# A change to a kernel

A Trainium2 kernel in raw Bass. Each change is traced through the code before it is run; then its result is given, and at the end why.

## The inputs

From the reference program:

~~~python
D_MODEL = 2048
BATCH = 1
SEQ = 256
DEPTH = 1
MEM_LEN = 256
EPS = 1e-6
SGU_HEADS = 8
SGU_DIM = 128
SGU_CHUNK = 128
SGU_WIDTH = SGU_HEADS * SGU_DIM
DIFF_HEADS = 8
DIFF_QK_DIM = 64
DIFF_V_DIM = 128
DIFF_WIDTH = DIFF_HEADS * DIFF_V_DIM
DIFF_QK_WIDTH = DIFF_HEADS * 2 * DIFF_QK_DIM
Q_BLOCK = 128
MIX_WIDTH = SGU_WIDTH + DIFF_WIDTH
IN_WIDTH = 2 * SGU_WIDTH + 2 * DIFF_QK_WIDTH + DIFF_WIDTH
REL_BUCKETS = 32
REL_MAX_DIST = 128
CROSS_HEADS = 4
CROSS_HEAD_DIM = D_MODEL // CROSS_HEADS
PEER_HEADS = 8
PEER_NKEYS = 128
PEER_N_EXPERTS = PEER_NKEYS * PEER_NKEYS
PEER_QDIM = 256
PEER_HALF = PEER_QDIM // 2
PEER_TOPK = 16
PEER_CHUNK = 128
kernel_name = "hybrid_sgu_diffattn_peer_layer"
~~~

The reference program's inputs, by name, type and shape:

~~~text
x: float32 [1, 256, 2048]
mem: float32 [1, 256, 2048]
norm_mix_g: float32 [1, 2048]
w_in: float32 [1, 2048, 5120]
sgu_norm_g: float32 [1, 8, 128]
sgu_w: float32 [1, 8, 128, 128]
sgu_b: float32 [1, 8, 128]
q_norm_g: float32 [1, 64]
k_norm_g: float32 [1, 64]
lambda_q1: float32 [1, 64]
lambda_k1: float32 [1, 64]
lambda_q2: float32 [1, 64]
lambda_k2: float32 [1, 64]
diff_subln_g: float32 [1, 128]
rel_bias: float32 [32, 8]
w_out: float32 [1, 2048, 2048]
norm_cross_g: float32 [1, 2048]
norm_mem_g: float32 [1, 2048]
w_cq: float32 [1, 2048, 2048]
w_ckv: float32 [1, 2048, 4096]
cq_norm_g: float32 [1, 512]
ck_norm_g: float32 [1, 512]
w_co: float32 [1, 2048, 2048]
norm_ffn_g: float32 [1, 2048]
peer_wq: float32 [1, 2048, 2048]
peer_keys: float32 [1, 8, 2, 128, 128]
peer_u: float32 [1, 16384, 2048]
peer_v: float32 [1, 16384, 2048]
~~~

## The kernel

This version passes the check below. Parts that the changes do not touch are left out, as marked.

~~~python
from contextlib import ExitStack
import concourse.bass as bass
from concourse import mybir
ALU = mybir.AluOpType
ACT = mybir.ActivationFunctionType
AX = mybir.AxisListType
F32 = mybir.dt.float32
F32R = mybir.dt.float32r
U32 = mybir.dt.uint32
ds = bass.ds
P = 128
D = 2048
KC = D // P
TT = 2
TOK = TT * P
# ... lines 16 to 21 left out
LEAD = 3
# ... lines 23 to 27 left out
PH, NK, TOPK = 8, 128, 16
HALF = NK // 2
# ... lines 30 to 32 left out
BLK = KC
N_IN, N_CKV, N_OUT, N_CQ, N_CO, N_PQ = 10, 8, 4, 4, 4, 4
# ... lines 35 to 39 left out
U_PQ = U_CO + N_CO * BLK
U_U = [U_PQ + N_PQ * BLK, 0]
U_V = [U_U[0] + HALF * 4, 0]
U_U[1] = U_V[0] + HALF * 4
U_V[1] = U_U[1] + HALF * 4
U_END = U_V[1] + HALF * 4
# ... lines 46 to 51 stand in the diff
ZU, ZV, ZQ, ZK, ZVD = 0, 1024, 2048, 3072, 4096
MEM = 18432
SG, WS = 22528, 23552
KV = 18432
H = 26624
BI = 30720
# ... lines 58 to 67 left out
W = 16384
R = G + HALF // 2 * TOK
SPITCH = 384
def at_least(eng, sem, value):
    if not isinstance(value, int) or value > 0:
        eng.wait_ge(sem, value)
class Steps:
    def __init__(self, eng, sem):
        self.eng, self.sem, self.n = eng, sem, 0
# ... lines 77 to 87 left out
def hybrid_layer(nc, x, mem, w_in, w_ckv, w_out, w_cq, w_co, peer_wq, peer_u, peer_v, peer_keys, mix_g, mem_g,
                 cross_g, ffn_g, sgu_g, sgu_w, sgu_b, q_g, k_g, lambdas, subln_g, rel_bias, bucket_of, cq_g, ck_g, out):
    ctx = ExitStack()
    with ctx:
        def sb(name, shape, dt=F32):
            return ctx.enter_context(nc.sbuf_tensor(name, shape, dt))
        def sem(name):
            return ctx.enter_context(nc.semaphore(name))
        with nc.sbuf_tensor("m_hi", [P, KC, TOK], F32R) as m_hi, nc.sbuf_tensor("m_lo", [P, KC, TOK], F32R) as m_lo:
            pass
        arena = sb("arena", [P, 32768])
# ... lines 99 to 109 stand in the diff
        w_lo = sb("w_lo", [P, SLOTS, SUB], F32R)
        a_hi = sb("a_hi", [P, KC, TOK], F32R)
        a_lo = sb("a_lo", [P, KC, TOK], F32R)
        ident = sb("ident", [P, P])
        iota = sb("iota", [P, NK])
        gains = sb("gains", [P, 5, KC])
# ... lines 116 to 124 left out
        def ar(col, *dims):
# ... lines 126 to 128 left out
            v = arena[:, col:col + n]
# ... lines 130 to 143 left out
        keysT, pq, sc = ar(KEYS, 2 * PH, NK), ar(PQ, TT, D), ar(PQ, TT, 2 * PH, NK)
# ... lines 145 to 149 left out
        def mix_chunks(a, i):
            return a[:].rearrange("p (s h) t -> p s h t", s=2)[:, :, ds(i, 1), :].rearrange("p s o t -> p s (o t)")
        def pk(col, m):
            return arena[:, PK + col + P * m:PK + col + P * (m + 1)]
# ... lines 154 to 157 left out
        qk_st = wk[:, 0:512].rearrange("p (a b) -> p a b", a=4)
# ... lines 159 to 171 left out
        ps = [ctx.enter_context(nc.psum_tensor(f"ps{i}", [P, 512], F32)) for i in range(8)]
# ... lines 173 to 175 left out
        used = sem("used")
# ... lines 177 to 185 left out
        gain_in, mem_in, small_in = sem("gain_in"), sem("mem_in"), sem("small_in")
# ... lines 187 to 194 left out
        qk_scaled, qk_turned, qk_ready = sem("qk_scaled"), sem("qk_turned"), sem("qk_ready")
# ... lines 196 to 199 left out
        kc_ready, x_rms = sem("kc_ready"), sem("x_rms")
        x_score, x_max, x_prob, x_rsum = sem("x_score"), sem("x_max"), sem("x_prob"), sem("x_rsum")
        x_pT, x_pT_out, x_o, x_o_out = sem("x_pT"), sem("x_pT_out"), sem("x_o"), sem("x_o_out")
        xn_ready = sem("xn_ready")
        keys_in, h_saved = sem("keys_in"), sem("h_saved")
        sc_ps, sc_out = sem("sc_ps"), sem("sc_out")
# ... lines 206 to 215 stand in the diff
        block = ctx.enter_context(nc.Block())
        @block.sync
        def _(sp):
            def tile(u, src, row):
                s = (u // 2) % SLOTS
                if u >= 2 * SLOTS:
                    sp.wait_ge(lo_done, u - 2 * SLOTS + 2)
                sp.dma_start(raw[:, s], src[row].rearrange("p (a n) -> p a n", a=2)).then_inc(raw_in[s], 16)
            def tiles(u0, src, row0, count):
                with sp.Fori(0, count // SLOTS) as i:
                    for s in range(SLOTS):
# ... lines 227 to 236 stand in the diff
            for col, g in enumerate((mem_g, cross_g, ffn_g)):
                sp.dma_start(gains[:, col + 1, :], g).then_inc(small_in, 16)
            sp.dma_start(gains[:, 4, 0:4], cq_g).then_inc(small_in, 16)
            sp.dma_start(gains[:, 4, 4:8], ck_g).then_inc(small_in, 16)
            sp.dma_start(sgb[:], sgu_b).then_inc(small_in, 16)
            for c in range(2):
                sp.dma_start(qkg[64 * c:64 * c + 64, 0:1], q_g).then_inc(small_in, 16)
                sp.dma_start(qkg[64 * c:64 * c + 64, 1:2], k_g).then_inc(small_in, 16)
            sp.dma_start(subg[:], subln_g.partition_broadcast(P)).then_inc(small_in, 16)
            sp.dma_start(lamv, lambdas.partition_broadcast(P)).then_inc(small_in, 16)
            sp.dma_start(sgg, sgu_g.partition_broadcast(P)).then_inc(small_in, 16)
            sp.dma_start(wst, sgu_w).then_inc(small_in, 16)
            sp.dma_start(memr, mem_t).then_inc(mem_in, 16)
# ... lines 250 to 252 left out
            sp.wait_ge(logit_ready, 2 * DIFF_H)
            sp.dma_start(keysT, peer_keys).then_inc(keys_in, 16)
# ... lines 255 to 257 left out
            for half in range(2):
                tiles(U_U[half], peer_u, half * HALF * 2, HALF * 2)
                tiles(U_V[half], peer_v, half * HALF * 2, HALF * 2)
        @block.gpsimd
        def _(pool):
            g = Steps(pool, pool_step)
            g.run(pool.memset(ident[:], 0.0))
            pool.affine_select(out=ident[:], in_=ident[:], compare_op=ALU.not_equal, fill=1.0, base=0,
                               pattern=[[-1, P]], channel_multiplier=1).then_inc(consts, 1)
            pool.iota(iota[:], pattern=[[1, NK]], base=0, channel_multiplier=0,
# ... lines 268 to 281 left out
            pool.affine_select(out=bias, in_=bias, compare_op=ALU.is_ge, fill=NEG, base=P,
                               pattern=[[0, DIFF_H], [-1, TOK]], channel_multiplier=1).then_inc(masked, 1)
            pool.wait_ge(sgu_out, 1)
            with pool.Fori(0, DIFF_H) as i:
                pool.wait_ge(qk_turned, i + 1)
                pool.tensor_copy(u_st, z[:, :, ds(i * P + ZU, P)]).then_inc(u_staged, 1)
# ... lines 288 to 294 stand in the diff
                    s, m = n // 2, n % 2
                    pool.wait_ge(acc_out, half * 8 + n + 1)
                    pool.dma_start(out_t[:, m, s * NB:(s + 1) * NB], res[:, m, s * NB:(s + 1) * NB]).then_inc(stored, 16)
                pool.wait_ge(stored, 128 * (half + 1))
        @block.scalar
        def _(act):
            st_ = Steps(act, act_step)
            def hi(u):
                act.wait_ge(raw_in[u % 8 // 2], 16 * (u // 8 + 1))
                at_least(act, used, u - 3)
                act.activation(w_hi[:, u % 4], raw[:, u % 8 // 2, u % 2], ACT.Copy).then_inc(hi_done, 1)
            def hi_loop(i, per, u0, r):
                s = (r % 8) // 2
                act.wait_ge(raw_in[s], i * (2 * per) + 16 * ((u0 + r) // 8 + 1))
                act.wait_ge(used, i * per + (u0 + r - 3))
                act.activation(w_hi[:, r % 4], raw[:, s, r % 2], ACT.Copy).then_inc(hi_done, 1)
            def copy_block(u_end, parity, dst, scale, func=ACT.Copy):
                act.wait_ge(used, u_end)
# ... lines 313 to 315 left out
            def turn_part(t, j, bank, gain, dst=a_hi):
                act.wait_ge(turned[t], j + 1)
                if gain is None:
                    ins = act.activation(dst[:, 2 * j:2 * j + 2, :], ps[bank][:].rearrange("p (a b) -> p a b", a=2), ACT.Copy)
                else:
                    for kk in range(2):
                        k = 2 * j + kk
                        ins = act.activation(dst[:, k, :], ps[bank][:, kk * TOK:(kk + 1) * TOK], ACT.Copy,
                                             scale=gains[:, gain, k:k + 1])
                ins.then_inc(turn_hi[t], 1)
            def turn_whole(t, j, bank, dst, gain):
                act.wait_ge(turned[t], j + 1)
                for kk in range(2):
                    ins = act.activation(dst(kk), ps[bank][:, kk * TOK:(kk + 1) * TOK], ACT.Copy, scale=gain(kk))
                ins.then_inc(turn_out[t], 1)
            def square(n, m, src, junk_):
                st_.run(act.activation(junk_, src[:, m], ACT.Square, accum_out=ss[:, 2 * n + m:2 * n + m + 1]))
# ... lines 333 to 344 stand in the diff
                    if b == 0 and r % 2 == 0 and 2 <= r <= 10:
                        turn_part("x", r // 2 + 2, 4 + (r // 2 + 2) % 4, 0)
                    if b == 0 and r in (11, 13):
                        if r == 11:
                            for s in range(SLOTS):
                                act.wait_ge(x_in[s], 16)
# ... lines 351 to 353 left out
                    if b == 1 and r == 2:
                        act.wait_ge(small_in, 16 * SMALLS)
                        act.wait_ge(toep_ps, 1)
                        act.activation(toep, ps[7][0:8, 0:SPITCH], ACT.Copy).then_inc(toep_sb, 1)
# ... lines 358 to 376 left out
                    act.wait_ge(rstds, 1)
                copy_block(U_IN + (b + 1) * BLK, b % 2, lambda m: z[:, m, b * NB:(b + 1) * NB], lambda m: rs[:, m:m + 1],
                           ACT.Gelu if b < 4 else ACT.Copy)
            act_n0 = st_.n
            def head(i, odd):
                h = i * 2 + odd
# ... lines 383 to 397 stand in the diff
                            for c in range(2):
                                ins = act.activation(logit[:, qt, c, 0:kn], logit[:, qt, c, 0:kn], ACT.Exp,
# ... lines 400 to 409 stand in the diff
                                                   accum_out=sm[:, 1, 8 + m:9 + m]))
                        act.activation(sm[:, 1, 8:10], sm[:, 1, 8:10], ACT.Sqrt, bias=eps[:, 0:1],
                                       scale=1.0 / DIFF_V).then_inc(o_rms, 1)
                    if r == 15:
                        act.wait_ge(turned["mix"], h + 1)
                        act.activation(mix_chunks(a_hi, h), ps[7][:].rearrange("p (a b) -> p a b", a=2),
                                       ACT.Copy).then_inc(turn_hi["mix"], 1)
                copy_block(i * (2 * BLK) + (U_CKV + (odd + 1) * BLK), odd, lambda m: kv[:, m, ds(h * NB, NB)],
                           lambda m: rs[:, 2 + m:3 + m])
            with act.Fori(0, DIFF_H // 2) as i:
# ... lines 420 to 422 left out
            def cross(h, r):
                if r == 1:
                    for g in range(2):
                        turn_whole("cq", 2 * h + g, 4 + g, lambda kk: qT[h % 2][:, 2 * g + kk],
                                   lambda kk: gains[:, 4, 2 * g + kk:2 * g + kk + 1])
# ... lines 428 to 440 left out
                if r == 7:
                    act.wait_ge(x_pT, h + 1)
                    act.activation(cpT[:, h % 2], ps[7][:].rearrange("p (n q) -> p n q", q=P), ACT.Copy).then_inc(x_pT_out, 1)
# ... lines 444 to 446 left out
            for b in range(N_OUT):
                for r in range(BLK):
                    hi(U_OUT + b * BLK + r + LEAD)
# ... lines 450 to 455 left out
                    if b == 2 and r % 2:
                        j = r // 2
                        turn_whole("ck", j, 4 + j % 2, lambda kk: kT[:, 2 * j + kk],
                                   lambda kk: gains[:, 4, 4 + (2 * j + kk) % CH:5 + (2 * j + kk) % CH])
            for b in range(N_CQ):
                for r in range(BLK):
                    hi(U_CQ + b * BLK + r + LEAD)
# ... lines 463 to 475 left out
            for b in range(N_CO):
                for r in range(BLK):
                    hi(U_CO + b * BLK + r + LEAD)
# ... lines 479 to 482 left out
            def peer_queries(b, r):
# ... lines 484 to 486 left out
                if r == 5:
                    for m in range(TT):
                        act.wait_ge(sc_ps, 2 * b + m + 1)
                        act.activation(sc[:, m, 4 * b:4 * b + 4], ps[4 + m][:].rearrange("p (a k) -> p a k", k=NK),
                                       ACT.Copy).then_inc(sc_out, 1)
            for b in range(N_PQ):
                for r in range(BLK):
                    hi(U_PQ + b * BLK + r + LEAD)
# ... lines 495 to 505 left out
                        turn_part("h2n", r // 2, 6 + r // 2 % 2, 3)
                if b == 0:
                    act.wait_ge(rstds, 4)
                copy_block(U_PQ + (b + 1) * BLK, b % 2, lambda m: pq[:, m, b * NB:(b + 1) * NB], lambda m: rs[:, 6 + m:7 + m])
            def activations(i, half, it0, tokens, after=None):
                def gelu(jl):
                    act.wait_ge(used, i * 8 + (U_U[half] + 8 * it0 + 4 * (jl + 1)))
# ... lines 513 to 520 stand in the diff
                        hi(U_U[half] + 8 * (it0 + i) + r + LEAD)
                    else:
                        hi_loop(i, 8, U_U[half] + 8 * it0, r + LEAD)
                    if after:
# ... lines 525 to 537 stand in the diff
                if r == 1:
                    for m in range(TT):
                        act.wait_ge(gate_in, m + 1)
                        act.activation(pk_gate(m), pk_gate(m), ACT.Exp).then_inc(gate_exp, 1)
            for half in range(2):
                if half == 0:
                    activations(0, 0, 0, 0, after=lambda r: peer_queries(N_PQ - 1, r))
                    with act.Fori(1, PLAIN - 1) as i:
# ... lines 546 to 557 stand in the diff
                        hi_loop(i, 8, U_V[half], r + LEAD)
                        if r == 1:
                            act.wait_ge(coef, i * 2 + (half * HALF + 2))
                            act.wait_ge(used, i * 8 + U_V[half])
                            act.activation(c_hi[:, 1], arena[:, ds(i * (2 * TOK) + (G + TOK), TOK)], ACT.Copy).then_inc(coef_hi, 1)
                        if r == 5:
                            act.wait_ge(coef, i * 2 + (half * HALF + 3))
                            act.wait_ge(used, i * 8 + (U_V[half] + 4))
                            act.activation(c_hi[:, 0], arena[:, ds(i * (2 * TOK) + (G + 2 * TOK), TOK)], ACT.Copy).then_inc(coef_hi, 1)
                for r in range(8):
                    u = U_V[half] + 8 * (ITS - 1) + r + LEAD
                    if u < U_END:
                        hi(u)
                    if r == 1:
                        coefficient_hi(half, HALF - 1, 1)
        @block.vector
        def _(dve):
            st_ = Steps(dve, dve_step)
            TTT, TS, STT = dve.tensor_tensor, dve.tensor_scalar, dve.scalar_tensor_tensor
            def lo(u):
                if u < U_END:
                    dve.wait_ge(hi_done, u + 1)
                    TTT(w_lo[:, u % 4], raw[:, u % 8 // 2, u % 2], w_hi[:, u % 4].bitcast(F32), ALU.subtract).then_inc(lo_done, 1)
            def lo_loop(i, per, u0, r):
                dve.wait_ge(hi_done, i * per + (u0 + r + 1))
                TTT(w_lo[:, r % 4], raw[:, (r % 8) // 2, r % 2], w_hi[:, r % 4].bitcast(F32), ALU.subtract).then_inc(lo_done, 1)
            def turn_rest(t, j, bank, gain, dhi=a_hi, dlo=a_lo):
                dve.wait_ge(turn_hi[t], j + 1)
                src = ps[bank][:]
                if gain is None:
                    ins = TTT(dlo[:, 2 * j:2 * j + 2, :], src.rearrange("p (a b) -> p a b", a=2),
                              dhi[:, 2 * j:2 * j + 2, :].bitcast(F32), ALU.subtract)
                else:
                    for kk in range(2):
                        k = 2 * j + kk
                        ins = STT(dlo[:, k, :], src[:, kk * TOK:(kk + 1) * TOK], gains[:, gain, k:k + 1],
                                  dhi[:, k, :].bitcast(F32), ALU.mult, ALU.subtract)
                ins.then_inc(turn_out[t], 1)
            def reciprocal_rms(n):
                dve.wait_ge(sums, n + 1)
# ... lines 598 to 607 stand in the diff
                rows = sq[:, 1024 * m:1024 * (m + 1)]
                if n < 2:
                    st_.run(TTT(rows, src[:, m], src[:, m], ALU.mult))
                else:
                    ins = dve.tensor_reduce(out_[:, m], rows.rearrange("p (g c) -> p g c", c=width), AX.X, ALU.add)
                    if m == 0:
# ... lines 614 to 616 left out
            for b in range(N_IN):
                for r in range(BLK):
                    lo(U_IN + b * BLK + r + LEAD)
# ... lines 620 to 627 left out
                    if b == 3 and r == 11:
# ... lines 629 to 631 left out
                        st_.run(TS(subg[:], subg[:], 1.0 - LAM_INIT, None, ALU.mult))
# ... lines 633 to 665 left out
                    if b == 9 and r == 5:
                        dve.wait_ge(lam_exp, 1)
                        st_.run(TS(lam[:, 5:6], lam[:, 3:4], LAM_INIT, None, ALU.subtract))
                        st_.run(TTT(lam[:, 4:5], lam[:, 5:6], lam[:, 2:3], ALU.subtract))
            n0 = st_.n
            def head(i, odd):
                h = i * 2 + odd
                st_.n = i * 20 + (10 * odd + n0)
                for t in range(2):
                    src = z[:, :, ds(h * P + (ZQ + 1024 * t), P)].rearrange("p m (c d) -> p m c d", c=2)
                    ins = TTT(qk_st[:, 2 * t:2 * t + 2, :].rearrange("p m (c d) -> p m c d", c=2), src,
                              stg[:, :, ds(h * 2 + 16 * t, 2)].unsqueeze(3).to_broadcast([P, TT, 2, DIFF_D]), ALU.mult)
# ... lines 678 to 684 stand in the diff
                            st_.run(STT(logit[:, qt, :, 0:kn], ps[5 + qt][:, 0:2 * kn].rearrange("p (c k) -> p c k", c=2),
                                        DIFF_D ** -0.5, bias[:, ds(h, 1), TOK - kn:TOK].to_broadcast([P, 2, kn]),
# ... lines 687 to 693 stand in the diff
                            dve.wait_ge(prob_ready, i * 4 + (2 * odd + qt + 1))
                            st_.run(dve.reciprocal(s_, s_))
                            st_.done(TTT(s_[:, 1:2], s_[:, 1:2], lam[:, 4:5], ALU.mult))
# ... lines 697 to 703 stand in the diff
                        TTT(o_st, o_st, subg[:].unsqueeze(1).to_broadcast([P, TT, DIFF_V]), ALU.mult).then_inc(o_ready, 1)
                    if r == 15:
                        dve.wait_ge(turn_hi["mix"], h + 1)
                        TTT(mix_chunks(a_lo, h), ps[7][:].rearrange("p (a b) -> p a b", a=2), mix_chunks(a_hi, h).bitcast(F32),
                            ALU.subtract).then_inc(turn_out["mix"], 1)
            dve.wait_ge(evac, N_IN)
            dve.wait_ge(masked, 2)
            with dve.Fori(0, DIFF_H // 2) as i:
# ... lines 712 to 714 left out
            def add_block(u_end, b):
                dve.wait_ge(used, u_end)
# ... lines 717 to 720 left out
            def cross(h, r):
                n = slice(2 * h, 2 * h + 2)
                if r == 4:
                    dve.wait_ge(x_rms, h + 1)
                    st_.run(dve.reciprocal(sm[:, 2, n], sm[:, 2, n]))
                    st_.run(TS(sm[:, 2, n], sm[:, 2, n], CROSS_D ** -0.5, None, ALU.mult))
# ... lines 727 to 729 left out
                if r == 9:
# ... lines 731 to 733 left out
                    for qt in range(TT):
                        ins = TS(oc[:, qt, h * CROSS_D:(h + 1) * CROSS_D], ps[4 + qt][:], sm[:, 1, 2 * h + qt:2 * h + qt + 1],
# ... lines 736 to 740 left out
            for b in range(N_OUT):
                for r in range(BLK):
                    lo(U_OUT + b * BLK + r + LEAD)
# ... lines 744 to 765 left out
            for b in range(N_CQ):
                for r in range(BLK):
                    lo(U_CQ + b * BLK + r + LEAD)
# ... lines 769 to 775 left out
            for b in range(N_CO):
                for r in range(BLK):
                    lo(U_CO + b * BLK + r + LEAD)
# ... lines 779 to 806 left out
            for b in range(N_PQ):
                for r in range(BLK):
                    lo(U_PQ + b * BLK + r + LEAD)
                    if b == 0:
# ... lines 811 to 815 left out
                        if r in (14, 15):
                            m = r - 14
                            TS(xn[:, m], xh[:, m], rs[:, 6 + m:7 + m], None, ALU.mult).then_inc(xn_ready, 1)
# ... lines 819 to 824 left out
            last_plain = U_U[0] + 8 * (PLAIN - 1)
            nxt, debt = [U_U[0]], [0]
            def stream_to(u):
                while nxt[0] <= u:
                    lo(nxt[0] + LEAD)
# ... lines 830 to 836 left out
            for b in (2, 3):
                for n in range(8):
                    pick_keys(b, n)
                    beside((2 - n % 2 + 1) * 2 * NK, 6 - 2 * (n % 2))
            for m in range(TT):
# ... lines 842 to 857 left out
                st_.done(TS(pk(2048, m).bitcast(U32), pos, 4, None, ALU.logical_shift_right))
                st_.run(TS(pk(2304, m).bitcast(U32), pos, 15, None, ALU.bitwise_and))
                for c in range(2):
                    st_.run(dve.tensor_copy(pk(2560, m), pk(2048 + 256 * c, m).bitcast(U32)))
                    place = pk(2560, m).rearrange("p (h k) -> p h k", h=PH)
                    st_.run(TTT(eq, iota[:, 0:TOPK].unsqueeze(1).unsqueeze(1).to_broadcast(shape),
                                place.unsqueeze(3).to_broadcast(shape), ALU.is_equal))
# ... lines 865 to 871 left out
                TTT(gate, top, top[:, :, 0:1].to_broadcast([P, PH, TOPK]), ALU.subtract).then_inc(gate_in, 1)
            stream_to(last_plain + 1)
            for m in range(TT):
                gate = pk_gate(m).rearrange("p (h k) -> p h k", h=PH)
                dve.wait_ge(gate_exp, m + 1)
                st_.run(dve.tensor_reduce(sm[:, m, 0:PH], gate, AX.X, ALU.add))
# ... lines 878 to 893 stand in the diff
                v = acts[:, ds(j, 1), :]
                TTT(v, v, gates_by_key[:, ds(j, 1), :], ALU.mult).then_inc(coef, 1)
            def remainder(half, j, parity):
                dve.wait_ge(coef_hi, j + (half * HALF + 1))
                TTT(c_lo[:, parity:parity + 1], acts[:, ds(j, 1), :], c_hi[:, parity:parity + 1].bitcast(F32),
                    ALU.subtract).then_inc(coef_ready, 1)
            def add_sums(half, n):
# ... lines 901 to 903 left out
                dve.wait_ge(used, U_V[half] + 4 * (HALF - 1) + s + 1)
                v = res[:, m, s * NB:(s + 1) * NB]
                TTT(v, ps[4 * m + s][:], v, ALU.add).then_inc(acc_out, 1)
            for half in range(2):
                if half:
                    for r in range(8):
# ... lines 910 to 927 stand in the diff
                        remainder(half, 0, 0)
                dve.wait_ge(gelu_done, (half + 1) * HALF)
                with dve.Fori(0, ITS - 1) as i:
                    for r in range(8):
                        lo_loop(i, 8, U_V[half], r + LEAD)
                        if r % 4 == 0:
# ... lines 934 to 936 left out
                for r in range(8):
                    lo(U_V[half] + 8 * (ITS - 1) + r + LEAD)
                    if r == 0:
                        product(half, HALF - 1)
                    if r == 2:
                        remainder(half, HALF - 1, 1)
# ... lines 943 to 947 left out
        def _(pe):
            def turn(t, j, bank, src):
                for kk in range(2):
                    for m in range(TT):
                        ins = pe.transpose(ps[bank][:, kk * TOK + m * P:kk * TOK + (m + 1) * P], src(m, 2 * j + kk), ident[:])
# ... lines 953 to 955 left out
            def chunk(k, r, bank, ahi, alo):
# ... lines 957 to 961 left out
                ins.then_inc(used, 1)
# ... lines 963 to 966 left out
            def x_turn(j):
                if j % 2 == 0:
                    pe.wait_ge(x_in[j // 2], 16)
                at_least(pe, turn_out["x"], j - 3)
# ... lines 971 to 1006 left out
            def memory_turn(r):
                if r % 2 == 0:
# ... lines 1009 to 1012 left out
                    at_least(pe, turn_out["mem"], j - 3)
                    turn("mem", j, 4 + j % 4, columns_of(memr))
            beside = {0: later_x_turn, 1: bias_rows, 2: memory_turn, 6: spatial_gating}
            for b in range(N_IN):
                if b >= 2:
                    pe.wait_ge(evac, b - 1)
# ... lines 1019 to 1033 stand in the diff
                            for c in range(2):
# ... lines 1035 to 1054 stand in the diff
                            ins = pe.transpose(ps[7][:, n * P:(n + 1) * P], (u_st if n < 2 else o_st)[:, n % 2], ident[:])
                        ins.then_inc(turned["mix"], 1)
            pe.wait_ge(sgu_out, 1)
            with pe.Fori(0, DIFF_H // 2) as i:
                for odd in range(2):
                    head(i, odd)
# ... lines 1061 to 1070 left out
            def keys_turn(r):
                residual_turn("h1", 2)(r)
                if r % 2 == 0:
# ... lines 1074 to 1076 left out
                    at_least(pe, turn_out["ck"], j - 1)
# ... lines 1078 to 1086 left out
            def cross(h):
                def after(r):
# ... lines 1089 to 1100 left out
                    if r == 6:
                        pe.wait_ge(x_prob, h + 1)
                        for qt in range(TT):
                            for mt in range(TT):
                                n = 2 * qt + mt
                                ins = pe.transpose(ps[7][:, n * P:(n + 1) * P], cp[:, h % 2, qt, mt * P:(mt + 1) * P], ident[:])
# ... lines 1107 to 1131 left out
            def peer_queries(b, r):
# ... lines 1133 to 1136 left out
                if r == 3:
                    pe.wait_ge(turn_out["pq"], 2 * b + 2)
                    pe.wait_ge(keys_in, 16)
                    for m in range(TT):
                        for a in range(4):
                            hc = 4 * b + a
                            ins = pe.matmul(ps[4 + m][:, a * NK:(a + 1) * NK], pqT[:, hc, m * P:(m + 1) * P], keysT[:, hc],
                                            start=True, stop=True)
                        ins.then_inc(sc_ps, 1)
            def queries_and_turn(r):
                peer_queries(0, r)
                if r % 2 == 0:
# ... lines 1149 to 1151 left out
                    at_least(pe, turn_out["h2n"], j - 1)
# ... lines 1153 to 1161 left out
            def activations(i, half, it0, tokens, after=None):
                for r in range(8):
                    jl = r // 4
                    if r % 4 == 0:
                        at_least(pe, gelu_done, i * 2 + (half * HALF + 2 * it0 + jl - 1))
                    pe.wait_ge(lo_done, i * 8 + (U_U[half] + 8 * it0 + r + 1))
                    for dd in range(4):
                        k = 4 * (r % 4) + dd
                        o, uh, ul = ps[jl][:, 0:TOK], w_hi[:, r % 4, dd * P:(dd + 1) * P], w_lo[:, r % 4, dd * P:(dd + 1) * P]
                        pe.matmul(o, uh, a_hi[:, k], start=(k == 0), stop=False)
                        pe.matmul(o, uh, a_lo[:, k], start=False, stop=False)
                        ins = pe.matmul(o, ul, a_hi[:, k], start=False, stop=(k == KC - 1))
                    ins.then_inc(used, 1)
                    if after:
# ... lines 1176 to 1185 stand in the diff
                    j, s = r // 4, r % 4
                    if s == 0:
                        pe.wait_ge(coef_ready, i * 2 + (half * HALF + j + 1))
                    pe.wait_ge(lo_done, i * 8 + (U_V[half] + r + 1))
                    if first and r < 2:
                        pe.wait_ge(gelu_done, (half + 1) * HALF - 1 + r)
# ... lines 1192 to 1194 left out
                        pe.matmul(o, sh, w_lo[:, r % 4], start=False, stop=False)
                        ins = pe.matmul(o, sl, w_hi[:, r % 4], start=False, stop=last and j == 1)
                    ins.then_inc(used, 1)
            def turn_picks(r):
                if r == 6:
                    pe.wait_ge(picks_ready, 2)
# ... lines 1201 to 1222 stand in the diff
                    outputs(i, half, False, False)
                outputs(ITS - 1, half, False, True)
def kernel(**inputs):
    import numpy as np
    import concourse.bacc as bacc
    from concourse import mybir as _mybir
# ... lines 1229 to 1240 left out
    arrays = {
# ... lines 1242 to 1244 left out
        "peer_u": a["peer_u"][0].reshape(NK, NK, 2, 8, P).transpose(1, 2, 4, 3, 0).reshape(2 * NK, P, 8 * NK),
        "peer_v": a["peer_v"][0].reshape(NK, NK, 2, 1024).transpose(1, 2, 0, 3).reshape(2 * NK, NK, 1024),
        "peer_keys": a["peer_keys"][0].reshape(2 * PH, NK, P).transpose(2, 0, 1),
        "mix_g": columns(a["norm_mix_g"][0]), "mem_g": columns(a["norm_mem_g"][0]),
# ... lines 1249 to 1257 left out
    args = {k[3:]: nc.dram_tensor(k, v.shape, _mybir.dt.from_np(v.dtype), kind="ExternalInput").ap() for k, v in arrays.items()}
    out = nc.dram_tensor("out", (TOK, D), _mybir.dt.float32, kind="ExternalOutput").ap()
# ... lines 1260 to 1262 left out
~~~

## The check

Each version is built for the chip and then run in the instruction-level simulator with its race detector on. The run must end, and the outputs must be finite and agree with the reference within bounds. A version can fail by a data race, a semaphore race, a deadlock, NaN or inf, wrong values, a read of memory that it has not written, or a refusal by the build. The simulator fills memory that was never written with NaN and refuses most reads of bytes that still belong to an earlier tile. The race detector takes semaphore waits and drains, with what follows from them, as order. Queue order serves between TensorE's matmuls and transposes, except in the row-tile case below; on another engine it does not order a compute instruction's write after an earlier compute instruction's read, whatever the distance. It also counts as data races, when nothing orders them, two engines on one PSUM bank and 32-partition quadrant, reads included; two matmuls from different row tiles of one tiling mode into one bank and quadrant; and two Pool instructions in which different Q7 cores both read or both write the same 16 partitions, the cores being counted from each operand's start partition. A wait on an engine's compute instruction covers its earlier compute instructions. Most reads of SBUF or PSUM bytes last written under another tensor's name are refused, padding included.

## Change 1, to the kernel above

~~~diff
--- before.py
+++ after.py
@@ -46,6 +46,7 @@
 ITS = HALF // 2
 TPI = 16
 PLAIN = ITS - TOK // TPI - 1
+HOT = 4
 MT = 0
 Z = 8192
 ZW = 5120
@@ -99,11 +100,13 @@
         with ExitStack() as late:
             def lsb(name, shape, dt=F32):
                 return late.enter_context(nc.sbuf_tensor(name, shape, dt))
-            hot1 = lsb("hot1", [P, 8, NK])
-            hot2 = lsb("hot2", [P, 8, HALF])
+            hot1 = lsb("hot1", [P, HOT, NK])
+            hot2 = lsb("hot2", [P, HOT, NK])
+            pickT = lsb("pickT", [P, 3, TOK])
+            with nc.sbuf_tensor("gate_st", [P, 2, 8, HALF], F32) as gate_st:
+                pass
             c_hi = lsb("c_hi", [P, 2, TOK], F32R)
             c_lo = lsb("c_lo", [P, 2, TOK], F32R)
-            pickT = lsb("pickT", [P, 3, TOK])
         wk = sb("wk", [P, 3328])
         raw = sb("raw", [P, SLOTS, 2, SUB])
         w_hi = sb("w_hi", [P, SLOTS, SUB], F32R)
@@ -206,10 +209,12 @@
         gate_in, gate_exp, picks_ready = sem("gate_in"), sem("gate_exp"), sem("picks_ready")
         gelu_done = sem("gelu_done")
         hot_ready, gate_ps, gate_out = sem("hot_ready"), sem("gate_ps"), sem("gate_out")
+        gates_saved, gates_back = sem("gates_saved"), sem("gates_back")
         coef, coef_hi, coef_ready = sem("coef"), sem("coef_hi"), sem("coef_ready")
         acc_out, res_in, stored = sem("acc_out"), sem("res_in"), sem("stored")
         scratch = nc.dram_tensor("toeplitz_rows", [DIFF_H, SPITCH], F32, kind="Internal").ap()
         shifted = nc.dram_tensor("toeplitz_copies", [DIFF_H, P, SPITCH], F32, kind="Internal").ap()
+        later_gates = nc.dram_tensor("later_gates", [P, TOK * HALF], F32, kind="Internal").ap()
         x_t = x.rearrange("(t p) d -> p t d", p=P)
         mem_t = mem.rearrange("(t p) d -> p t d", p=P)
         out_t = out.rearrange("(t p) d -> p t d", p=P)
@@ -227,10 +232,9 @@
                         sp.wait_ge(lo_done, i * (2 * SLOTS) + (u0 + 2 * s - 2 * SLOTS + 2))
                         sp.dma_start(raw[:, s], src[ds(i * SLOTS + (row0 + s), 1)]
                                      .rearrange("o p (a n) -> p (o a) n", a=2)).then_inc(raw_in[s], 16)
+            sp.dma_start(gains[:, 0, :], mix_g).then_inc(gain_in, 16)
             for s in range(SLOTS):
                 sp.dma_start(xh[:, :, s * NB:(s + 1) * NB], x_t[:, :, s * NB:(s + 1) * NB]).then_inc(x_in[s], 16)
-                if s == 0:
-                    sp.dma_start(gains[:, 0, :], mix_g).then_inc(gain_in, 16)
                 tile(2 * s, w_in, s)
             sp.dma_start(onehot, bucket_of).then_inc(onehot_in, 16)
             sp.dma_start(relb, rel_bias).then_inc(onehot_in, 16)
@@ -288,7 +292,19 @@
             pool.wait_ge(added, N_OUT + N_CO)
             pool.dma_start(out_t, xh).then_inc(h_saved, 16)
             pool.wait_ge(h_saved, 16)
+            with pool.Fori(0, TOK // TPI) as i:
+                for b in range(2):
+                    pool.wait_ge(gate_out, i * 4 + (2 * b + 2))
+                    pool.dma_start(later_gates[:, ds(i * (TPI * HALF) + 8 * b * HALF, 8 * HALF)],
+                                   gate_st[:, b].rearrange("p a b -> p (a b)")).then_inc(gates_saved, 16)
             for half in range(2):
+                if half:
+                    pool.wait_ge(coef, HALF)
+                    pool.wait_ge(gates_saved, 16 * TOK // 8)
+                    with pool.Fori(0, TOK // TPI) as i:
+                        pool.wait_ge(used, i * 8 + U_U[1])
+                        pool.dma_start(arena[:, ds(i * (TPI * HALF) + W, TPI * HALF)],
+                                       later_gates[:, ds(i * (TPI * HALF), TPI * HALF)]).then_inc(gates_back, 16)
                 pool.wait_ge(coef_ready, half * HALF + HALF // 2 + 16)
                 pool.dma_start(res, out_t).then_inc(res_in, 16)
                 for n in range(8):
@@ -333,12 +349,11 @@
             def root(n):
                 act.activation(rs[:, 2 * n:2 * n + 2], ss[:, 2 * n:2 * n + 2], ACT.Sqrt, bias=eps[:, 0:1],
                                scale=1.0 / D).then_inc(sums, 1)
-            for u in range(LEAD):
-                hi(u)
             act.wait_ge(gain_in, 16)
             act.wait_ge(consts, 4)
             for j in range(3):
                 turn_part("x", j, 4 + j % 4, 0)
+                hi(j)
             for b in range(N_IN):
                 for r in range(BLK):
                     hi(U_IN + b * BLK + r + LEAD)
@@ -383,15 +398,15 @@
                 st_.n = i * 4 + (2 * odd + act_n0)
                 for r in range(BLK):
                     hi_loop(i, 2 * BLK, U_CKV, odd * BLK + r + LEAD)
-                    if r == 0:
+                    if r == 1:
                         act.wait_ge(qk_turned, h + 1)
                         for c in range(2):
                             rows = slice(64 * c, 64 * c + 64)
                             act.activation(qz[rows, c], ps[4][rows, 0:TOK], ACT.Copy, scale=qkg[rows, 0:1])
                         act.activation(kz, ps[4][:, TOK:2 * TOK], ACT.Copy, scale=qkg[:, 1:2]).then_inc(qk_ready, 1)
-                    if r == 1:
+                    if r == 2:
                         act.activation(sm[:, 2, 15:16], eps[:], ACT.Exp)
-                    if r == 3:
+                    if r == 4:
                         for qt in range(TT):
                             kn = P * (qt + 1)
                             act.wait_ge(logit_ready, i * 4 + (2 * odd + qt + 1))
@@ -400,10 +415,10 @@
                                                      bias=sm[:, 0, 2 * qt + c:2 * qt + c + 1],
                                                      accum_out=sm[:, 1, 2 * qt + c:2 * qt + c + 1])
                             ins.then_inc(prob_ready, 1)
-                    if r == 8:
+                    if r == 9:
                         act.wait_ge(aT_ps, h + 1)
                         act.activation(aT, ps[4][:, 0:3 * P].rearrange("p (a b) -> p a b", a=3), ACT.Copy).then_inc(aT_ready, 1)
-                    if r == 10:
+                    if r == 11:
                         act.wait_ge(o_ps, h + 1)
                         for m in range(TT):
                             st_.run(act.activation(junk, ps[5][:, m * DIFF_V:(m + 1) * DIFF_V], ACT.Square,
@@ -513,8 +528,12 @@
                     act.activation(arena[:, ds(i * (2 * TOK) + (G + (2 * it0 + jl) * TOK), TOK)], ps[jl][:, 0:TOK],
                                    ACT.Gelu).then_inc(gelu_done, 1)
                 def gates(g):
-                    act.wait_ge(gate_ps, i * TPI + (8 + half * TOK + 8 * g + 8))
-                    act.activation(arena[:, ds(i * (TPI * HALF) + (W + 8 * g * HALF), 8 * HALF)], ps[2 + g][:],
+                    act.wait_ge(gate_ps, i * TPI + (HOT + HOT * (g + 1)))
+                    at_least(act, gates_saved, i * 32 + 16 * (g // 2 - 1))
+                    src = ps[2 + g][:].rearrange("p (t j) -> p t j", j=NK)
+                    act.activation(arena[:, ds(i * (TPI * HALF) + (W + HOT * g * HALF), HOT * HALF)]
+                                   .rearrange("p (t j) -> p t j", j=HALF), src[:, :, 0:HALF], ACT.Copy)
+                    act.activation(gate_st[:, g // 2, HOT * (g % 2):HOT * (g % 2 + 1), :], src[:, :, HALF:NK],
                                    ACT.Copy).then_inc(gate_out, 1)
                 for r in range(8):
                     if isinstance(i, int):
@@ -525,13 +544,15 @@
                         after(r)
                     if r == 5:
                         gelu(0)
-                        if tokens:
-                            gates(0)
+                    if tokens and r in (3, 5, 7):
+                        gates(r // 2 - 1)
                 gelu(1)
                 if tokens:
-                    gates(1)
+                    gates(3)
             def coefficient_hi(half, j, parity):
                 act.wait_ge(coef, half * HALF + j + 1)
+                if half == 0 and j == 0:
+                    act.wait_ge(gates_saved, 16 * TOK // 8)
                 act.wait_ge(used, U_V[half] + 4 * (j - 1) if j else U_U[half])
                 act.activation(c_hi[:, parity], arena[:, ds(j * TOK + G, TOK)], ACT.Copy).then_inc(coef_hi, 1)
             def gate_exponentials(r):
@@ -546,12 +567,15 @@
                         activations(i, 0, 0, 0)
                     activations(PLAIN - 1, 0, 0, 0, after=gate_exponentials)
                     act.wait_ge(h_saved, 16)
+                    activations(0, 0, PLAIN, TPI)
+                    with act.Fori(1, TOK // TPI) as i:
+                        activations(i, 0, PLAIN, TPI)
                 else:
-                    with act.Fori(0, PLAIN) as i:
+                    with act.Fori(0, ITS // 2) as i:
                         activations(i, 1, 0, 0)
                     act.wait_ge(stored, 128)
-                with act.Fori(0, TOK // TPI) as i:
-                    activations(i, half, PLAIN, TPI)
+                    with act.Fori(ITS // 2, ITS - 1) as i:
+                        activations(i, 1, 0, 0)
                 activations(ITS - 1, half, 0, 0, after=lambda r: coefficient_hi(half, 0, 0) if r == 4 else None)
                 with act.Fori(0, ITS - 1) as i:
                     for r in range(8):
@@ -598,10 +622,9 @@
                 dve.reciprocal(rs[:, 2 * n:2 * n + 2], rs[:, 2 * n:2 * n + 2]).then_inc(rstds, 1)
             def spread(v, n):
                 return v.unsqueeze(2).to_broadcast([P, v.shape[1], n])
-            for u in range(LEAD):
-                lo(u)
             for j in range(3):
                 turn_rest("x", j, 4 + j % 4, 0)
+                lo(j)
             zv = z[:, :, ZV:ZV + 1024]
             def group_squares(n, src, out_, width):
                 m = n % 2
@@ -678,7 +701,7 @@
                 ins.then_inc(qk_scaled, 1)
                 for r in range(BLK):
                     lo_loop(i, 2 * BLK, U_CKV, odd * BLK + r + LEAD)
-                    if r == 2:
+                    if r == 3:
                         for qt in range(TT):
                             kn = P * (qt + 1)
                             dve.wait_ge(score_ps, i * 4 + (2 * odd + qt + 1))
@@ -687,7 +710,7 @@
                                         ALU.mult, ALU.add))
                             dve.tensor_reduce(sm[:, 0, 2 * qt:2 * qt + 2], logit[:, qt, :, 0:kn], AX.X, ALU.max,
                                               negate=True).then_inc(logit_ready, 1)
-                    if r == 5:
+                    if r == 6:
                         for qt in range(TT):
                             kn = P * (qt + 1)
                             s_ = sm[:, 1, 2 * qt:2 * qt + 2]
@@ -697,7 +720,7 @@
                             st_.run(TS(logit[:, qt, 0, 0:kn], logit[:, qt, 0, 0:kn], s_[:, 0:1], None, ALU.mult))
                             STT(logit[:, qt, 0, 0:kn], logit[:, qt, 1, 0:kn], s_[:, 1:2], logit[:, qt, 0, 0:kn],
                                 ALU.mult, ALU.add).then_inc(a_ready, 1)
-                    if r == 11:
+                    if r == 12:
                         dve.wait_ge(o_rms, h + 1)
                         st_.run(dve.reciprocal(sm[:, 1, 8:10], sm[:, 1, 8:10]))
                         st_.run(TTT(o_st, ps[5][:, 0:TOK].rearrange("p (m d) -> p m d", m=TT), spread(sm[:, 1, 8:10], DIFF_V), ALU.mult))
@@ -878,16 +901,16 @@
                 st_.run(dve.reciprocal(sm[:, m, 0:PH], sm[:, m, 0:PH]))
                 TTT(gate, gate, spread(sm[:, m, 0:PH], TOPK), ALU.mult).then_inc(picks_ready, 1)
             stream_to(last_plain + 7)
-            dve.wait_ge(gate_ps, 8)
+            dve.wait_ge(gate_ps, HOT)
             for n in range(3):
                 st_.done(dve.tensor_copy(pickT[:, n], ps[4 + n][:, 0:TOK]))
             st_.settle()
-            def hot_rows(half, i, tk):
-                s = tk % 8
-                dve.wait_ge(gate_ps, i * TPI + (half * TOK + tk + 1))
+            def hot_rows(i, tk):
+                s = tk % HOT
+                dve.wait_ge(gate_ps, i * TPI + (tk + 1))
                 col = ds(i * TPI + tk, 1)
                 TS(hot1[:, s], iota[:], pickT[:, 0, col], pickT[:, 2, col], ALU.is_equal, ALU.mult)
-                TS(hot2[:, s], iota[:, HALF * half:HALF * (half + 1)], pickT[:, 1, col], None, ALU.is_equal).then_inc(hot_ready, 1)
+                TS(hot2[:, s], iota[:], pickT[:, 1, col], None, ALU.is_equal).then_inc(hot_ready, 1)
             gates_by_key = ar(W, TOK, HALF).rearrange("p t j -> p j t")
             acts = ar(G, HALF, TOK)
             def product(half, j):
@@ -910,18 +933,22 @@
                         lo(U_U[1] + r + LEAD)
                         if r < 5:
                             add_sums(0, r + 3)
-                    with dve.Fori(1, PLAIN) as i:
+                    with dve.Fori(1, ITS - 1) as i:
                         for r in range(8):
                             lo_loop(i, 8, U_U[1], r + LEAD)
-                with dve.Fori(0, TOK // TPI) as i:
-                    for r in range(8):
-                        for n in range(TPI // 8):
-                            hot_rows(half, i, r * (TPI // 8) + n)
-                        lo_loop(i, 8, U_U[half] + 8 * PLAIN, r + LEAD)
+                else:
+                    with dve.Fori(0, TOK // TPI) as i:
+                        for r in range(8):
+                            hot_rows(i, 2 * r)
+                            hot_rows(i, 2 * r + 1)
+                            lo_loop(i, 8, U_U[0] + 8 * PLAIN, r + LEAD)
                 for r in range(8):
                     lo(U_U[half] + 8 * (ITS - 1) + r + LEAD)
                     if r == 3:
-                        dve.wait_ge(gate_out, (half + 1) * TOK // 8)
+                        if half:
+                            dve.wait_ge(gates_back, 16 * TOK // TPI)
+                        else:
+                            dve.wait_ge(gate_out, TOK // HOT)
                         dve.wait_ge(gelu_done, half * HALF + 1)
                         product(half, 0)
                     if r == 5:
@@ -1019,15 +1046,16 @@
                 block(U_IN, b, before=parts_of("x") if b == 0 else None, after=beside.get(b))
             def head(i, odd):
                 h = i * 2 + odd
-                pe.wait_ge(qk_scaled, h + 1)
-                for n in range(4):
-                    ins = pe.transpose(ps[4][:, n * P:(n + 1) * P], qk_st[:, n], ident[:])
-                ins.then_inc(qk_turned, 1)
                 pe.wait_ge(evac, h + (N_IN - 1))
                 for r in range(BLK):
                     pe.wait_ge(lo_done, i * (2 * BLK) + (U_CKV + odd * BLK + r + 1))
                     chunk(r, r, 2 * odd, m_hi, m_lo)
-                    if r == 1:
+                    if r == 0:
+                        pe.wait_ge(qk_scaled, h + 1)
+                        for n in range(4):
+                            ins = pe.transpose(ps[4][:, n * P:(n + 1) * P], qk_st[:, n], ident[:])
+                        ins.then_inc(qk_turned, 1)
+                    if r == 2:
                         pe.wait_ge(qk_ready, h + 1)
                         for qt in range(TT):
                             kn = P * (qt + 1)
@@ -1035,20 +1063,20 @@
                                 ins = pe.matmul(ps[5 + qt][:, c * kn:(c + 1) * kn], qz[:, c, qt * P:(qt + 1) * P], kz[:, 0:kn],
                                                 start=True, stop=True)
                             ins.then_inc(score_ps, 1)
-                    if r == 7:
+                    if r == 8:
                         for qt in range(TT):
                             pe.wait_ge(a_ready, i * 4 + (2 * odd + qt + 1))
                             for kt in range(qt + 1):
                                 ins = pe.transpose(ps[4][:, (qt + kt) * P:(qt + kt + 1) * P], logit[:, qt, 0, kt * P:(kt + 1) * P], ident[:])
                         ins.then_inc(aT_ps, 1)
-                    if r == 9:
+                    if r == 10:
                         pe.wait_ge(aT_ready, h + 1)
                         for qt in range(TT):
                             for kt in range(qt + 1):
                                 ins = pe.matmul(ps[5][:, qt * DIFF_V:(qt + 1) * DIFF_V], aT[:, qt + kt],
                                                 z[:, kt, ds(h * DIFF_V + ZVD, DIFF_V)], start=(kt == 0), stop=(kt == qt))
                         ins.then_inc(o_ps, 1)
-                    if r == 13:
+                    if r == 14:
                         pe.wait_ge(u_staged, h + 1)
                         pe.wait_ge(o_ready, h + 1)
                         for n in range(4):
@@ -1176,10 +1204,10 @@
                         after(r)
                     for n in range(tokens // 8):
                         tk = r * (tokens // 8) + n
-                        if tk % 8 == 0:
-                            at_least(pe, gate_out, i * 2 + (half * TOK // 8 + tk // 8 - 1))
-                        pe.wait_ge(hot_ready, i * TPI + (half * TOK + tk + 1))
-                        pe.matmul(ps[2 + tk // 8][:, (tk % 8) * HALF:(tk % 8 + 1) * HALF], hot1[:, tk % 8], hot2[:, tk % 8],
+                        if tk % HOT == 0:
+                            at_least(pe, gate_out, i * 4 + (tk // HOT - 3))
+                        pe.wait_ge(hot_ready, i * TPI + (tk + 1))
+                        pe.matmul(ps[2 + tk // HOT][:, (tk % HOT) * NK:(tk % HOT + 1) * NK], hot1[:, tk % HOT], hot2[:, tk % HOT],
                                   start=True, stop=True).then_inc(gate_ps, 1)
             def outputs(i, half, first, last):
                 for r in range(8):
@@ -1201,22 +1229,22 @@
                     for n, col in enumerate((2816, 3072, 3328)):
                         for m in range(TT):
                             ins = pe.transpose(ps[4 + n][:, m * P:(m + 1) * P], pk(col, m), ident[:])
-                    ins.then_inc(gate_ps, 8)
+                    ins.then_inc(gate_ps, HOT)
             for half in range(2):
                 if half == 0:
                     activations(0, 0, 0, 0, after=lambda r: peer_queries(N_PQ - 1, r))
                     with pe.Fori(1, PLAIN - 1) as i:
                         activations(i, 0, 0, 0)
                     activations(PLAIN - 1, 0, 0, 0, after=turn_picks)
+                    activations(0, 0, PLAIN, TPI)
+                    with pe.Fori(1, TOK // TPI) as i:
+                        activations(i, 0, PLAIN, TPI)
                 else:
                     pe.wait_ge(acc_out, 1)
                     activations(0, 1, 0, 0, after=lambda r: pe.wait_ge(acc_out, 3) if r == 3 else None)
-                    with pe.Fori(1, PLAIN) as i:
+                    with pe.Fori(1, ITS - 1) as i:
                         activations(i, 1, 0, 0)
                     pe.wait_ge(acc_out, 8)
-                activations(0, half, PLAIN, TPI)
-                with pe.Fori(1, TOK // TPI) as i:
-                    activations(i, half, PLAIN, TPI)
                 activations(ITS - 1, half, 0, 0)
                 outputs(0, half, True, False)
                 with pe.Fori(1, ITS - 1) as i:
~~~

### Trace

**Step 1. The hunks.**
- Constant `HOT = 4`.
- Late tensors: hot1 and hot2 become [P,4,128], pickT moves forward, and gate_st [P,2,8,64] is freed at once so that c_hi/c_lo lie over it.
- New semaphores gates_saved and gates_back, and DRAM tensor later_gates.
- SP: the gains column 0 load is issued before the x loads.
- Pool: 32 stores gate_st → later_gates, and 16 loads later_gates → arena W.
- ACT and DVE start-up: hi(j)/lo(j) go after each of the three x turns.
- Heads: every side step moves one r later, on ACT, DVE and PE.
- ACT gates(g): banks 2 to 5, two copies each. coefficient_hi gains a gates_saved wait, and half 1 loses its token loop.
- DVE: hot_rows loses its half, and product waits on gates_back in half 1.
- PE: token matmuls are N=128, four to a bank. turn_picks adds HOT.

**Step 2. Late space.** hot1 2048 + hot2 2048 + pickT 3072 + c_hi 2048 + c_lo 2048 = 11264 bytes. The old set was 13312, which equals wk's 3328×4. gate_st is 2×8×64×4 = 4096 bytes, exactly c_hi + c_lo. The overlay fits. Earlier users of wk are partly left out, so pickT's new place over them is not judged.

**Step 3. Start-up.** Can `turn_part` before `hi(j)` block? turn_part waits for PE's transposes, which need x_in[0] and x_in[1]. The first eight raw tiles need no lo_done, so SP issues every x load freely. PE's turn j needs turn_out only from j=4. No cycle shows in the printed lines.

**Step 4. Heads.** PE at r=0 does chunk 0, then transposes into ps[4]. ACT at r=1 first does unit 4, needing one used unit, which chunk 0 gave. PE at r=2 waits qk_ready, from ACT r=1. DVE r=3 waits score_ps (PE 2), ACT r=4 waits logit_ready (DVE 3), DVE r=6 waits prob_ready (ACT 4), PE r=8 waits a_ready (DVE 6), ACT r=9 waits aT_ps (PE 8), PE r=10 waits aT_ready (ACT 9), ACT r=11 waits o_ps (PE 10), DVE r=12 waits o_rms, PE r=14 waits o_ready, and r=15 turns. ACT at r needs `used` at r, which PE posts in chunk r-1, before its side step there. Each wait points to work already reachable. The last reader of ps[4] in a head is ACT's aT, and PE waits aT_ready before the next head's transposes.

**Step 5. hot slots and gate_ps.** turn_picks gives 4. For token tk, slot tk%4 was last read by matmul tk-4, which takes gate_ps to 4+(tk-4)+1 = tk+1. `dve.wait_ge(gate_ps, i * TPI + (tk + 1))` is exactly that. Token 255 (i=15, tk=15) waits 256, matmul 251's value. Slots are safe.

**Step 6. Banks 2 to 5.** Bank 2+b in trip i was evacuated as gate_out number 4(i-1)+b+1 = 4i+b-3, and PE waits `i * 4 + (tk // HOT - 3)`. Trip 0 gives nonpositive values and is peeled. Banks 4 and 5 also hold pick transposes; DVE copies them to pickT and settles before the first hot_ready, which PE awaits. A row of four 128-column fp32 outputs is 2048 bytes, one bank. gates(g) waits 16i+4+4(g+1), all four tokens of the bank. These counts agree.

**Step 7. gate_st reuse.** ACT writes gate_st[:, g//2] after `at_least(act, gates_saved, i * 32 + 16 * (g // 2 - 1))`. Pool stores number 2i+1 (b=0) and 2i+2 (b=1) in trip i. In trip 1, g=0 overwrites buffer 0, which store 1 reads; the value is 32-16 = 16. The number matches if store 1 finishes first. Must it?

Pool issues store 1 at gate_out ≥ 2 and store 2 at gate_out ≥ 4, with no gates_saved wait between them. ACT's gates(2) and gates(3) of trip 0 wait on 0, which is skipped, so they do not need store 1 either. Trip 0's gates(3) precedes trip 1's gates(0) on ACT, so store 2 may be issued and in flight when the wait for 16 runs. Both stores add to the one semaphore.

The Trainium skill's DMA page states that each engine posts its own +1, that DMAs on one queue do not complete in order, and that with two in flight on one semaphore a wait for the first can be filled by the second's early increments. It asks for one semaphore per in-flight slot. Here 16 can be, say, 10 from store 1 and 6 from store 2. Thus different increments can meet the wait.

A middle trip repeats it: i=8, g=0 waits 240 (store 15) with store 16 possibly in flight; g=2 waits 256 while store 17 may be in flight. The last trip, i=15, waits 464 with store 30 issued. Nothing printed orders the pair. The buffer overwrite is exposed as a consequence, since store 1 may still be reading.

**Step 8. The other gates_saved waits.** `16 * TOK // 8` is 512 = 32 stores × 16, the full total, so those waits are unambiguous. ACT's guards c_hi over gate_st, Pool's the loads from later_gates; c_lo follows through coef_hi. gates_back is awaited only at 256 = 16 loads × 16, also a total.

**Step 9. Reload.** Pool waits `coef, HALF`, so all 64 products of half 0 have read arena W. Store column (16i+8b)·64 and load column 1024i agree, token-major. The DVE product of half 1 waits gates_back 256. Loads need `used` up to U_U[1]+120, reached before unit 8·31 of that half, so no cycle.

**Step 10. Half 1.** ACT waits stored 128 before trip 16, the first to write j=32, where R begins. Pool reaches those stores before the loads. PE's acc_out waits 1 and 3 free banks 0 and 1. gate_out now ends at 64 = TOK//HOT, and half 1 no longer waits for more.

**Step 11. Weighing.** The space, bank and slot counts hold. One fault stands: the intermediate gates_saved waits at ACT, first met in trip 1 at g=0 with value 16, which stores 1 and 2 can jointly satisfy. The order is missing on every schedule, and the semaphore rule is broken at the wait before the overwrite itself matters. The forecast is a semaphore race; a data race on gate_st is the second possibility.

Verdict before the run: it fails with a semaphore race (chance of passing: 12 in 100).

### Result

The version failed with a semaphore race.

~~~text
SemaphoreRace: Activation (I-11837) waits for semaphore $200 gates_saved >= 16, which can be met by Pool (I-635) (incremented it to 16) and also by Pool (I-643) (incremented it to 32): on hardware the wait may pass after either.
~~~

## Trying a fix

Step 7 found this: Activation's `gates_saved >= 16` is trip 1's `gates(0)` wait. Pool's I-635 (to 16) and I-643 (to 32) are the `b = 0` and `b = 1` stores, both possibly in flight. Each `gate_st` buffer needs its own semaphore; the totals must follow.

~~~diff
--- before.py
+++ after.py
@@ -210,5 +210,5 @@
         gelu_done = sem("gelu_done")
         hot_ready, gate_ps, gate_out = sem("hot_ready"), sem("gate_ps"), sem("gate_out")
-        gates_saved, gates_back = sem("gates_saved"), sem("gates_back")
+        gates_saved, gates_back = [sem(f"gates_saved{b}") for b in range(2)], sem("gates_back")
         coef, coef_hi, coef_ready = sem("coef"), sem("coef_hi"), sem("coef_ready")
         acc_out, res_in, stored = sem("acc_out"), sem("res_in"), sem("stored")
@@ -297,9 +297,10 @@
                     pool.wait_ge(gate_out, i * 4 + (2 * b + 2))
                     pool.dma_start(later_gates[:, ds(i * (TPI * HALF) + 8 * b * HALF, 8 * HALF)],
-                                   gate_st[:, b].rearrange("p a b -> p (a b)")).then_inc(gates_saved, 16)
+                                   gate_st[:, b].rearrange("p a b -> p (a b)")).then_inc(gates_saved[b], 16)
             for half in range(2):
                 if half:
                     pool.wait_ge(coef, HALF)
-                    pool.wait_ge(gates_saved, 16 * TOK // 8)
+                    for b in range(2):
+                        pool.wait_ge(gates_saved[b], 16 * TOK // TPI)
                     with pool.Fori(0, TOK // TPI) as i:
                         pool.wait_ge(used, i * 8 + U_U[1])
@@ -530,5 +531,5 @@
                 def gates(g):
                     act.wait_ge(gate_ps, i * TPI + (HOT + HOT * (g + 1)))
-                    at_least(act, gates_saved, i * 32 + 16 * (g // 2 - 1))
+                    at_least(act, gates_saved[g // 2], i * 16)
                     src = ps[2 + g][:].rearrange("p (t j) -> p t j", j=NK)
                     act.activation(arena[:, ds(i * (TPI * HALF) + (W + HOT * g * HALF), HOT * HALF)]
@@ -553,5 +554,6 @@
                 act.wait_ge(coef, half * HALF + j + 1)
                 if half == 0 and j == 0:
-                    act.wait_ge(gates_saved, 16 * TOK // 8)
+                    for b in range(2):
+                        act.wait_ge(gates_saved[b], 16 * TOK // TPI)
                 act.wait_ge(used, U_V[half] + 4 * (j - 1) if j else U_U[half])
                 act.activation(c_hi[:, parity], arena[:, ds(j * TOK + G, TOK)], ACT.Copy).then_inc(coef_hi, 1)
~~~

Trip i waits for 16i on its buffer's semaphore, exactly the stores of earlier trips. The next store there needs `gate_out` from copies behind that wait, so its increment is ordered after it. Both totals are 256, sixteen stores each. Trip 0 passes an integer 0 and skips. One more semaphore is used, and likely fits. The remaining risk is a hidden fault over left-out uses of `wk` or the arena. Chance of passing: 85 in 100.

The patched version passed the check.

The run confirms the simulator accepts separate counts for `gate_st`'s two buffers; the patched version was not run on a chip. The patch cures the fault: the next store on `gates_saved[b]` is ordered after ACT's `i * 16` wait. Both stores of a trip may still overlap. It costs one more semaphore. The sixteen loads share `gates_back`, which is awaited only at its total, so that place needs no mending. The split and the totals were tested only together.

## Why change 1 failed

The deciding rule, from the Trainium skill's DMA page, is that with two DMAs in flight on one semaphore a wait for the first can be filled by the second's early increments: a wait counts increments and cannot tell which DMA's engines posted them. Before the change, `gates` wrote only `arena` and waited for `gate_ps` alone, so it had no such wait. A chip could be harmed (not run): ACT may overwrite `gate_st[:, 0]` while its store still reads it, corrupting `later_gates`.

The trace in hindsight. The forecast was right, and step 7 decided it by the real cause. Its values for trips 8 and 15 recount correctly as stores 15 and 29, each with the following store possibly in flight.

One line of step 1 is too broad: not every side step of a head moves one r later, since the `if r == 15:` steps on ACT and DVE stay where they were, as step 4 has it. Step 3's "first eight raw tiles" is loose in its unit: `tile` moves two units per load, so `u >= 2 * SLOTS` spares `SLOTS` loads from the `lo_done` wait. The verdict rests on neither line.

Step 8's 512 is all 32 stores, so that wait is indeed unambiguous. Step 2 left `pickT`'s new place over lines not shown unjudged, and step 3 rested on printed lines; the patched version, which keeps both changes, settles these doubts for the simulator. The data race on `gate_st` that step 11 put second would follow from the same wait, and the patched version does not have it.

To carry over. When several DMAs share a semaphore, as the stores out of the double-buffered `gate_st` did here, check whether a DMA that a wait does not count can be in flight when that wait runs. If so, give each buffer its own semaphore, or order the later DMA after the wait or after the increments that the wait counts.
